# A change to a kernel

A Trainium2 kernel in Tile. Each change is traced through the code before it is run; then its result is given, and at the end why.

## The inputs

From the reference program:

~~~python
D_MODEL = 1024
BATCH = 1
SEQ = 1024
DEPTH = 1
D_MIX = D_MODEL
D_POOL = D_MIX // 2
D_LRU = D_MIX - D_POOL
POOL_WINDOWS = (2, 4, 8, 16)
N_POOL_GROUPS = len(POOL_WINDOWS)
POOL_GROUP_WIDTH = D_POOL // N_POOL_GROUPS
LRU_HEADS = 8
LRU_BLOCK = D_LRU // LRU_HEADS
CONV_WIDTH = 4
LRU_C = 8.0
D_FF = 4 * D_MODEL
PLE_DIM = 256
RMS_EPS = 1e-6
D_IN_PROJ = D_POOL + D_LRU + D_LRU
MIX_WIDTH = D_MODEL
ATTN_WIDTH = MIX_WIDTH // 2
SSM_WIDTH = MIX_WIDTH - ATTN_WIDTH
HEAD_DIM = 64
N_HEADS = ATTN_WIDTH // HEAD_DIM
DILATED_BRANCHES = ((128, 1), (512, 4), (2048, 16))
BLOCK = 128
SSM_GROUP = 16
N_SSM_GROUPS = SSM_WIDTH // SSM_GROUP
STATE_DIM = 64
D_FF_2 = 2816
IN_WIDTH = 3 * ATTN_WIDTH + SSM_WIDTH
NORM_EPS = 1e-6
DT_MIN = 1e-3
DT_MAX = 1e-1
_drawn_inputs = setup_inputs
def setup_inputs(seed=0):
    out = dict(first_inputs(seed))
    for name, value in second_inputs(seed + 1).items():
        if name != "x":
            out[name + "_2"] = value
    return out
def setup_inputs(seed=0):
    import zlib
    import numpy as np
    out = dict(_drawn_inputs(seed))
    spreads = {}
    factors = {'pool_b': 5.984,
     'conv_b': 5.14,
     'gate_a_b': 62.697,
     'gate_x_b': 43.799,
     'norm_ple_g': 8.0,
     'b_ple_gate': 64.0,
     'a_re_2': 200.0,
     'b_glu_2': 25.201,
     'ffn2_post_g_2': 3.535,
     'a_im_2': 35.368,
     'log_dt_2': 42.384,
     'b_re_2': 48.152,
     'b_im_2': 49.736,
     'c_re_2': 48.632,
     'c_im_2': 49.256}
    for name, (base, spread) in spreads.items():
        noise = np.random.default_rng([zlib.crc32(name.encode()), seed]).standard_normal(out[name].shape)
        drawn = base * np.exp(spread * noise) if base else spread * noise
        out[name] = __import__('jax').numpy.asarray(drawn.astype(out[name].dtype))
    for name, factor in factors.items():
        out[name] = (out[name] * factor).astype(out[name].dtype)
    return out
~~~

## The kernel

This version passes the check below. Parts that the changes do not touch are left out, as marked.

~~~python
from contextlib import ExitStack
import numpy as np
import concourse.bass as bass
import concourse.bacc as bacc
import concourse.tile as tile
from concourse import mybir
from concourse.bass_utils import run_bass_kernel_spmd
from concourse.masks import make_identity
F32 = mybir.dt.float32
F32R = mybir.dt.float32r
I32 = mybir.dt.int32
AF = mybir.ActivationFunctionType
ALU = mybir.AluOpType
PSUM = bass.MemoryType.PSUM
DRAM = bass.MemoryType.DRAM
P = 128
S = 1024
D = 1024
NT = S // P
H = 512
EPS = 1e-6
WINDOWS = (2, 4, 8, 16)
NEG = -1.0e30
NW = 5
NF = 22
LN2_HI, LN2_LO = 0.693359375, -2.12194440e-4
MAGIC = 12582912.0
VECS = (("norm_mix_g", 8), ("norm_mlp_g", 8), ("norm_ple_g", 8), ("ffn1_pre_g_2", 8), ("mix_pre_g_2", 8),
        ("ffn2_pre_g_2", 8), ("pool_b", 4), ("pool_scale", 4), ("conv_w", 16), ("conv_b", 4),
        ("gate_a_b", 4), ("gate_x_b", 4), ("lru_L", 4), ("b_glu_2", 4))
COL = {}
for _name, _n in VECS:
    COL[_name] = sum(COL_N for _, COL_N in VECS[: len(COL)])
NVEC = sum(n for _, n in VECS)
def up_pieces(w, starts):
    k = w.shape[0] // P
    return np.stack([w[:, c : c + P].reshape(k, P, P).transpose(1, 0, 2).reshape(P, k * P) for c in starts])
def half_pieces(w, c0):
    return np.stack([w[r : r + 256, c0 : c0 + H].reshape(2, P, H).transpose(1, 0, 2).reshape(P, 2 * H)
                     for r in range(0, w.shape[0], 256)])
def row_pieces(w):
    return w.reshape(-1, P, D)
def layout(a):
    a = {k: np.asarray(v) for k, v in a.items()}
    z = {}
    z["x"] = a["x"].reshape(S, D)
    z["vecs"] = np.concatenate([a[n].reshape(k, P) for n, k in VECS])
    z["rows"] = np.stack([a[n].reshape(D) for n in ("b_ple_gate", "norm_final_g", "ffn1_post_g_2", "mix_post_g_2",
                                                    "ffn2_post_g_2")])
    z["w_in"] = up_pieces(a["w_in"][0], range(0, 1536, P))
    z["w_out"] = row_pieces(a["w_out"][0])
    bd = np.zeros((P, 2, 4, P), np.float32)
    for n, name in enumerate(("gate_a_w", "gate_x_w")):
        for h in range(8):
            o = (h % 2) * 64
            bd[o : o + 64, n, h // 2, o : o + 64] = a[name][0, h]
    z["gates"] = bd.reshape(P, D)
    z["pool_w"] = a["pool_w"][0].transpose(1, 0, 2).reshape(P, H)
    z["w_up"] = up_pieces(a["w_up"][0], range(0, 4096, P))
    z["w_down"] = row_pieces(a["w_down"][0])
    z["pT"] = np.ascontiguousarray(a["p"][0, 0].T)
    z["w_proj"] = np.concatenate([half_pieces(a["w_ple_proj"][0], c) for c in (0, H)])
    z["w_gate"] = np.concatenate([half_pieces(a["w_ple_gate"][0], c) for c in (0, H)])
    for n in (1, 2):
        z["f%d_in" % n] = up_pieces(a["ffn%d_w_in_2" % n][0], range(0, 5632, P))
        z["f%d_out" % n] = row_pieces(a["ffn%d_w_out_2" % n][0])
    w = a["w_mix_in_2"][0]
    z["w_qk"] = up_pieces(w, [o + P * j for j in range(4) for o in (0, 512)])
    z["w_u"] = half_pieces(w, 1536)
    z["w_v"] = half_pieces(w, 1024)
    z["w_glu"] = up_pieces(a["w_glu_2"][0], range(0, 512, P))
    z["w_mo"] = row_pieces(a["w_mix_out_2"][0])
    dup = lambda v: np.concatenate([v, v], 0)
    z["s5a"] = np.concatenate([dup(a["a_re_2"][0].T), dup(a["a_im_2"][0].T),
                               np.broadcast_to(a["log_dt_2"][0], (P, 32))], 1)
    gp = lambda n, order: a[n][0].transpose(order).reshape(64, 512)
    br, bi = gp("b_re_2", (1, 0, 2)), gp("b_im_2", (1, 0, 2))
    cr, ci = gp("c_re_2", (2, 0, 1)), gp("c_im_2", (2, 0, 1))
    z["s5w"] = np.stack([np.concatenate([np.concatenate(v, 0) for v in w], 1)
                         for w in (((br, bi), (bi, br)), ((cr, ci), (ci, cr)))])
    z["s5d"] = np.ascontiguousarray(a["d_skip_2"][0].reshape(32, 16).T)
    dist = np.arange(P)[:, None] + 896 - np.arange(1024)[None, :]
    cnt = (dist <= 128) * 1 + ((dist % 4 == 0) & (dist <= 512)) * 1 + (dist % 16 == 0) * 1
    cnt = np.where(dist >= 0, cnt, 0)
    lnc = np.where(cnt > 0, np.log(np.maximum(cnt, 1)), NEG)
    z["bias"] = np.stack([-(2.0 ** -(h + 1)) * dist + lnc for h in range(8)]).astype(np.float32)
    return z
class Model:
    def __init__(self, ctx, tc, a, out):
        self.tc, self.nc, self.a, self.out = tc, tc.nc, a, out
        pool = lambda n, b, **k: ctx.enter_context(tc.tile_pool(name=n, bufs=b, **k))
        self.pc = pool("c", 1)
        self.pu = pool("u", 24)
        self.pw = pool("w", NW)
        self.pr = pool("r", 4)
        self.pt = pool("t", 5)
        self.psm = pool("sm", 8)
        self.pd = pool("d", 1, space=DRAM)
        self.ps = pool("ps", 8, space=PSUM)
    def u(self, name, dt=F32, shape=None, tag="u"):
        n = {"u": 24, "x": 8, "s": 4, "g": 1}[tag]
        return self.pu.tile(shape or [P, D], dt, name=name, tag=tag, bufs=n)
    def tmp(self, name, shape=None, dt=F32):
        return self.pt.tile(shape or [P, H], dt, name=name, tag="t")
    def sm(self, name, n=1):
        return self.psm.tile([P, n], F32, name=name, tag="s%d" % n, bufs=8 if n < 16 else 1)
    def bank(self, name="b"):
        return self.ps.tile([P, H], F32, name=name, tag="b")
    def consts(self):
        nc, a = self.nc, self.a
        self.idn = self.pc.tile([P, P], F32, name="idn")
        make_identity(nc, self.idn)
        self.mh = self.pc.tile([P, 1], F32, name="mh")
        nc.vector.memset(self.mh, -0.5)
        raw = self.tmp("vraw", [NVEC, P])
        nc.sync.dma_start(out=raw, in_=a["vecs"])
        pp = self.bank()
        nc.tensor.transpose(pp[:, :NVEC], raw, self.idn[:NVEC, :NVEC])
        self.cv = self.pc.tile([P, NVEC], F32, name="cv")
        nc.vector.tensor_copy(self.cv, pp[:, :NVEC])
    def c(self, name, k=0):
        j = COL[name] + k
        return self.cv[:, j : j + 1]
    def raw(self, src, shape=None, name="raw"):
        r = self.pr.tile([P] + (shape or [D]), F32, name=name, tag="raw")
        self.nc.sync.dma_start(out=r, in_=src)
        return r
    def plan(self):
        a = self.a
        q = []
        def add(name, which, k=None):
            for j in which:
                q.append((a[name][j], k))
        add("w_in", (4, 5, 8, 9, 6, 7, 10, 11, 2, 3, 0, 1), 8)
        add("w_out", (4, 5, 6, 7, 2, 3, 0, 1))
        for j in range(17):
            if j < 16:
                add("w_up", (2 * j, 2 * j + 1), 8)
            if j > 0:
                add("w_down", (2 * j - 2, 2 * j - 1))
        for n in range(2):
            add("w_proj", (n,), 2)
            add("w_gate", range(4 * n, 4 * n + 4), 2)
        def ffn(n):
            for j in range(NF // 2):
                for f in (2 * j, 2 * j + 1):
                    add("f%d_in" % n, (f, NF + f), 8)
                if 0 < j < NF // 2 - 1:
                    add("f%d_out" % n, (2 * j - 2, 2 * j - 1))
            add("f%d_out" % n, range(NF - 4, NF))
        ffn(1)
        add("w_qk", (0, 1), 8)
        add("w_u", range(4), 2)
        add("w_qk", range(2, 8), 8)
        add("w_v", range(4), 2)
        add("w_glu", range(4), 4)
        add("w_mo", (4, 5, 6, 7, 0, 1, 2, 3))
        ffn(2)
        self.queue, self.ahead, self.at = q, [], 0
    def fetch(self, src, k):
        nc = self.nc
        n = src.shape[-1]
        r = self.raw(src, [n])
        shape = [P, k, n // k] if k else [P, n]
        h = self.pw.tile(shape, F32R, name="wh", tag="wh")
        l = self.pw.tile(shape, F32R, name="wl", tag="wl")
        if k:
            r = r.rearrange("p (k f) -> p k f", k=k)
        nc.scalar.activation(h, r, AF.Copy)
        nc.gpsimd.tensor_tensor(l, r, h.bitcast(F32), op=ALU.subtract)
        return h, l
    def prefetch(self, n):
        while self.at < len(self.queue) and len(self.ahead) < n:
            self.ahead.append(self.fetch(*self.queue[self.at]))
            self.at += 1
    def take(self, m):
        self.prefetch(m)
        r, self.ahead = self.ahead[:m], self.ahead[m:]
        self.prefetch(NW - m)
        return r
    def rstd(self, src):
        nc = self.nc
        ss = self.sm("ss")
        junk = self.tmp("junk", [P, D], mybir.dt.bfloat16)
        nc.scalar.activation(junk, src, AF.Square, accum_out=ss)
        v = self.sm("v")
        nc.vector.tensor_scalar(out=v, in0=ss, scalar1=1.0 / D, scalar2=EPS, op0=ALU.mult, op1=ALU.add)
        r = self.sm("r")
        nc.gpsimd.tensor_tensor(r, v, self.mh, op=ALU.pow)
        return r
    def norm(self, src):
        nc = self.nc
        ss = self.sm("ss")
        xs = self.u("xs", tag="s")
        nc.scalar.activation(xs, src, AF.Square, accum_out=ss)
        v = self.sm("v")
        nc.vector.tensor_scalar(out=v, in0=ss, scalar1=1.0 / D, scalar2=EPS, op0=ALU.mult, op1=ALU.add)
        r = self.sm("r")
        nc.gpsimd.tensor_tensor(r, v, self.mh, op=ALU.pow)
        nc.vector.tensor_scalar(out=xs, in0=src, scalar1=r, scalar2=None, op0=ALU.mult)
        return xs
    def new_z(self, whole=False):
        if whole:
            f = [[self.u("zf", F32R) for _ in range(8)] for _ in range(2)]
            return lambda m, k, sl: f[m][k][:, sl]
        h = [[], []]
        def get(m, k, sl):
            n = sl.start // H
            if not h[n]:
                h[n] += [self.u("z", F32R, [P, 2, H]) for _ in range(8)]
            return h[n][k][:, m, slice(sl.start - n * H, sl.stop - n * H, sl.step)]
        return get
    def z_half(self, z, half, xs, gain):
        nc = self.nc
        sl = slice(half * H, half * H + H)
        for k in range(8):
            pp = self.bank()
            for q in range(4):
                nc.tensor.transpose(pp[:, q * P : (q + 1) * P], xs[q][:, k * P : (k + 1) * P], self.idn)
            g = self.c(gain, k)
            zh = z(0, k, sl)
            nc.scalar.activation(zh, pp, AF.Copy, scale=g)
            nc.vector.scalar_tensor_tensor(out=z(1, k, sl), in0=pp, scalar=g, in1=zh.bitcast(F32),
                                           op0=ALU.mult, op1=ALU.subtract)
    def norm_all(self, X, gain):
        z = self.new_z()
        for half in range(2):
            self.z_half(z, half, [self.norm(X[half * 4 + q]) for q in range(4)], gain)
        return z
    def ups(self, pieces, z, first=False):
        nc = self.nc
        nk = pieces[0][0].shape[1]
        def mm(pp, w, m, k, n, st, sp):
            nc.tensor.matmul(pp[n], w[:, k, :], z(m, k, slice(n * H, n * H + H)), start=st, stop=sp)
        if first:
            res = [[None, None] for _ in pieces]
            for n in range(2):
                for r, (wh, wl) in zip(res, pieces):
                    r[n] = self.bank()
                    for k in range(nk):
                        mm(r, wh, 0, k, n, k == 0, False)
                        mm(r, wh, 1, k, n, False, False)
                        mm(r, wl, 0, k, n, False, k == nk - 1)
            return res
        res = []
        for wh, wl in pieces:
            pp = [self.bank(), self.bank()]
            for k in range(nk):
                for n in range(2):
                    mm(pp, wh, 0, k, n, k == 0, False)
                for n in range(2):
                    mm(pp, wh, 1, k, n, False, False)
                for n in range(2):
                    mm(pp, wl, 0, k, n, False, k == nk - 1)
            res.append(pp)
        return res
    def down(self, hs, ws, X, init=False, done=None):
        nc = self.nc
        nf = len(hs)
        for t in range(NT):
            pp = [self.bank(), self.bank()]
            ts = slice(t * P, (t + 1) * P)
            for f in range(nf):
                hh, hl = hs[f]
                wh, wl = ws[f]
                for w in (wh, wl):
                    for n in range(2):
                        nc.tensor.matmul(pp[n], hh[:, ts], w[:, n * H : (n + 1) * H],
                                         start=f == 0 and w is wh, stop=False)
                for n in range(2):
                    nc.tensor.matmul(pp[n], hl[:, ts], wh[:, n * H : (n + 1) * H],
                                     start=False, stop=f == nf - 1)
            for n in range(2):
                sl = slice(n * H, n * H + H)
                if init:
                    nc.scalar.activation(X[t][:, sl], pp[n], AF.Copy)
                else:
                    nc.vector.tensor_tensor(X[t][:, sl], pp[n], X[t][:, sl], op=ALU.add)
            if done:
                done(t)
    def pool_in(self, g, pp):
        nc = self.nc
        w = WINDOWS[g]
        u = self.u("pu", tag="s")
        for n in range(2):
            nc.scalar.activation(u[:, n * H : (n + 1) * H], pp[n], AF.Copy)
        s, sh = u, 1
        while sh < w:
# ... lines 289 to 293 left out
        nc.vector.scalar_tensor_tensor(out=d[:, w - 1 :], in0=s[:, w - 1 :], scalar=1.0 / w,
                                       in1=u[:, w - 1 :], op0=ALU.mult, op1=ALU.subtract)
        e = self.sm("pe", 16)
        nc.vector.tensor_tensor(e[:, : w - 1], s[:, : w - 1], self.cnt[:, : w - 1], op=ALU.mult)
        nc.vector.tensor_tensor(d[:, : w - 1], e[:, : w - 1], u[:, : w - 1], op=ALU.subtract)
        return d
    def pool_out(self, g, d):
        nc = self.nc
        hi, lo = self.u("yh", F32R), self.u("yl", F32R)
        for n in range(2):
            sl = slice(n * H, n * H + H)
            q = self.bank()
            nc.tensor.matmul(q, self.pw_sb[:, g, :], d[:, sl], start=True, stop=True)
            y = self.tmp("py")
            nc.vector.tensor_scalar(out=y, in0=q, scalar1=self.c("pool_b", g), scalar2=self.c("pool_scale", g),
                                    op0=ALU.add, op1=ALU.mult)
            nc.scalar.activation(hi[:, sl], y, AF.Copy)
            nc.vector.tensor_tensor(lo[:, sl], y, hi.bitcast(F32)[:, sl], op=ALU.subtract)
        return hi, lo
    def lru_in(self, j, pp, pg):
        nc = self.nc
        u, xb = self.u("lu", tag="x"), self.u("xb", tag="s")
        for n in range(2):
            sl = slice(n * H, n * H + H)
            nc.scalar.activation(u[:, sl], pp[n], AF.Copy)
        nc.vector.tensor_scalar(out=xb, in0=u, scalar1=self.c("conv_w", 12 + j), scalar2=self.c("conv_b", j),
                                op0=ALU.mult, op1=ALU.add)
# ... lines 321 to 328 left out
    def lru_gates(self, st):
        nc = self.nc
        for s in st:
            j, xb = s["j"], s["xb"]
            r, i = s["r"], s["i"] = self.u("lr"), self.u("li")
            for n in range(2):
                sl = slice(n * H, n * H + H)
                for wt, bias, o in ((self.bda, "gate_a_b", r), (self.bdx, "gate_x_b", i)):
                    q = self.bank()
                    nc.tensor.matmul(q, wt[:, j, :], xb[:, sl], start=True, stop=True)
                    nc.scalar.activation(o[:, sl], q, AF.Sigmoid, bias=self.c(bias, j))
    def lru_out(self, st):
        nc = self.nc
        for s in st:
# ... lines 343 to 345 left out
            nc.scalar.activation(th, r, AF.Tanh, scale=self.nc8[:, j : j + 1])
            nc.gpsimd.tensor_tensor(s["i"], s["i"], s["xb"], op=ALU.mult)
            nc.vector.tensor_tensor(r, av, av, op=ALU.mult)
            nc.vector.scalar_tensor_tensor(out=th, in0=r, scalar=1.0, in1=th, op0=ALU.add, op1=ALU.mult)
# ... lines 350 to 352 left out
        for s in st:
# ... lines 354 to 357 left out
            nc.vector.tensor_tensor(th, th, s["gl"], op=ALU.mult)
            res.append(self.hilo(th))
        return res
    def mix_consts(self):
# ... lines 362 to 367 left out
        self.cnt = self.pc.tile([P, 16], F32, name="cnt")
        for t in range(15):
            nc.gpsimd.memset(self.cnt[:, t : t + 1], 1.0 / (t + 1))
        L = self.cv[:, COL["lru_L"] : COL["lru_L"] + 4]
        t = [self.pc.tile([P, 4], F32, name="ls%d" % k) for k in range(5)]
# ... lines 373 to 384 left out
        self.c8 = self.pc.tile([P, 4], F32, name="c8")
        self.nc8 = self.pc.tile([P, 4], F32, name="nc8")
        nc.vector.scalar_tensor_tensor(out=self.c8, in0=t[3], scalar=-16.0, in1=t[4], op0=ALU.mult, op1=ALU.add)
        nc.vector.tensor_scalar(out=self.nc8, in0=self.c8, scalar1=-1.0, scalar2=None, op0=ALU.mult)
    def mixer1(self):
        nc, a = self.nc, self.a
        X = [self.u("X", tag="x") for _ in range(NT)]
        for t in range(NT):
            nc.sync.dma_start(out=X[t], in_=a["x"][t * P : (t + 1) * P, :])
            if t == 3:
                self.prefetch(2)
        z = self.new_z()
        for half in range(2):
            self.z_half(z, half, [self.norm(X[half * 4 + q]) for q in range(4)], "norm_mix_g")
        y = {}
        st = []
        for jj in range(2):
            ul = self.ups(self.take(2), z, first=jj == 0)
            if jj == 0:
                self.mix_consts()
            else:
                self.lru_gates(st)
            ug = self.ups(self.take(2), z)
            st = [self.lru_in(2 * jj + f, ul[f], ug[f]) for f in range(2)]
            if jj == 0:
                st0 = st
            else:
                y[4], y[5] = self.lru_out(st0)
        u1 = [self.pool_in(2 + f, pp) for f, pp in enumerate(self.ups(self.take(2), z))]
        self.lru_gates(st)
        u0 = [self.pool_in(f, pp) for f, pp in enumerate(self.ups(self.take(2), z))]
        y[6], y[7] = self.lru_out(st)
        X = [self.u("X", tag="x") for _ in range(NT)]
        self.down([y[4], y[5]], self.take(2), X, init=True)
        y[3], y[2] = self.pool_out(3, u1[1]), self.pool_out(2, u1[0])
        y[1], y[0] = self.pool_out(1, u0[1]), self.pool_out(0, u0[0])
        for k in (6, 2):
            self.down([y[k], y[k + 1]], self.take(2), X)
        def residual(t):
            r = self.raw(a["x"][t * P : (t + 1) * P, :], name="xr")
            nc.gpsimd.tensor_tensor(X[t], X[t], r, op=ALU.add)
        self.down([y[0], y[1]], self.take(2), X, done=residual)
        return X
    def relu2(self, pp):
        nc = self.nc
        hh, hl = self.u("hh", F32R), self.u("hl", F32R)
        for n in range(2):
            sl = slice(n * H, n * H + H)
            r = self.tmp("r")
            nc.scalar.activation(r, pp[n], AF.Relu)
            nc.vector.tensor_tensor(r, r, r, op=ALU.mult)
            nc.scalar.activation(hh[:, sl], r, AF.Copy)
            nc.vector.tensor_tensor(hl[:, sl], r, hh.bitcast(F32)[:, sl], op=ALU.subtract)
        return hh, hl
    def mlp(self, X, aside={}):
        z = self.norm_all(X, "norm_mlp_g")
        prev = None
        for j in range(16):
            ups = self.ups(self.take(2), z, first=j == 0)
            hs = [self.relu2(pp) for pp in ups]
            if prev:
                self.down(prev, self.take(2), X)
            if j in aside:
                aside[j]()
            prev = hs
        self.down(prev, self.take(2), X)
    def ple(self, X, done=None):
        nc, a = self.nc, self.a
        pth = [self.u("pth", F32R) for _ in range(2)]
        ptl = [self.u("ptl", F32R) for _ in range(2)]
        for k in range(2):
            pt = self.raw(a["pT"][k * P : (k + 1) * P, :])
            nc.scalar.activation(pth[k], pt, AF.Copy)
            nc.gpsimd.tensor_tensor(ptl[k], pt, pth[k].bitcast(F32), op=ALU.subtract)
        gb = self.bcast(a["rows"][0], "bple")
        for n in range(2):
            (wh, wl), = self.take(1)
            pj = []
            for t in range(NT):
                ts = slice(t * P, (t + 1) * P)
                pp = self.bank()
                for k in range(2):
                    nc.tensor.matmul(pp, pth[k][:, ts], wh[:, k, :], start=k == 0, stop=False)
                    nc.tensor.matmul(pp, pth[k][:, ts], wl[:, k, :], start=False, stop=False)
                    nc.tensor.matmul(pp, ptl[k][:, ts], wh[:, k, :], start=False, stop=k == 1)
                if t % 2 == 0:
                    pj2 = self.u("pj", shape=[P, 2, H])
                nc.scalar.activation(pj2[:, t % 2, :], pp, AF.Copy)
                pj.append(pj2[:, t % 2, :])
            if n == 0:
                z = self.norm_all(X, "norm_ple_g")
            ws = self.take(4)
            sl = slice(n * H, n * H + H)
            for t in range(NT):
                ts = slice(t * P, (t + 1) * P)
                pp = self.bank()
                self.tokmm(pp, z, ts, ws)
                s = self.tmp("sg")
                nc.vector.tensor_tensor(s, pp, gb[:, sl], op=ALU.add)
                nc.scalar.activation(s, s, AF.Sigmoid)
                nc.gpsimd.tensor_tensor(s, s, pj[t], op=ALU.mult)
                nc.vector.tensor_tensor(X[t][:, sl], X[t][:, sl], s, op=ALU.add)
                if n == 1 and done:
                    done(t)
    def tokmm(self, pp, z, ts, ws):
        nc = self.nc
        for k in range(8):
            wh, wl = ws[k // 2]
            zh, zl = z(0, k, ts), z(1, k, ts)
            nc.tensor.matmul(pp, zh, wh[:, k % 2, :], start=k == 0, stop=False)
            nc.tensor.matmul(pp, zh, wl[:, k % 2, :], start=False, stop=False)
            nc.tensor.matmul(pp, zl, wh[:, k % 2, :], start=False, stop=k == 7)
    def bcast(self, v, name):
        t = self.u(name, tag="g")
        self.nc.sync.dma_start(out=t, in_=v.partition_broadcast(P))
        return t
    def spill(self, name):
        return [self.pd.tile([P, D], F32, name="%s%d" % (name, t), tag="%s%d" % (name, t)) for t in range(NT)]
    def enter2(self, X):
        nc = self.nc
        self.xd = self.spill("xa")
        gf, xs = [], []
        z = self.new_z()
        def done(t):
            if t == 0:
                gf.append(self.raw(self.a["rows"][1].partition_broadcast(P), name="gfin"))
            r = self.rstd(X[t])
            nc.vector.scalar_tensor_tensor(out=X[t], in0=X[t], scalar=r, in1=gf[0], op0=ALU.mult, op1=ALU.mult)
            nc.sync.dma_start(out=self.xd[t], in_=X[t])
            xs.append(self.norm(X[t]))
            if t % 4 == 3:
                self.z_half(z, t // 4, xs[t - 3 : t + 1], "ffn1_pre_g_2")
        return done, z
    def residual(self, Y, t, G, xin, xout):
        nc = self.nc
        x = self.raw(xin[t], name="xr")
        r = self.rstd(Y[t])
        nc.vector.scalar_tensor_tensor(out=Y[t], in0=Y[t], scalar=r, in1=G, op0=ALU.mult, op1=ALU.mult)
        nc.vector.tensor_tensor(x, x, Y[t], op=ALU.add)
        nc.sync.dma_start(out=xout[t], in_=x)
        return x
    def swiglu(self, pg, pu):
        nc = self.nc
        hh, hl = self.u("hh", F32R), self.u("hl", F32R)
        for n in range(2):
            sl = slice(n * H, n * H + H)
            s = self.tmp("sw")
            nc.scalar.activation(s, pg[n], AF.Silu)
            nc.vector.tensor_tensor(s, s, pu[n], op=ALU.mult)
            nc.scalar.activation(hh[:, sl], s, AF.Copy)
            nc.vector.tensor_tensor(hl[:, sl], s, hh.bitcast(F32)[:, sl], op=ALU.subtract)
        return hh, hl
    def ffn(self, z, done):
        Y = [self.u("Y", tag="x") for _ in range(NT)]
        prev = []
        nj = NF // 2
        for j in range(nj):
            hs = []
            for f in range(2):
                pg, pu = self.ups(self.take(2), z, first=j == 0)
                hs.append(self.swiglu(pg, pu))
            if 0 < j < nj - 1:
                self.down(prev, self.take(2), Y, init=j == 1)
                prev = []
            prev += hs
        self.down(prev, self.take(4), Y, done=lambda t: done(Y, t))
    def half_scale(self, row, name):
        g = self.bcast(self.a["rows"][row], name)
        self.nc.scalar.activation(g, g, AF.Copy, scale=0.5)
        return g
    def exp_acc(self, x, n, nw):
        v = self.nc.vector
        T = lambda k: self.sv[:, n + k * nw : n + (k + 1) * nw]
# ... lines 558 to 560 left out
        v.tensor_scalar(out=a, in0=a, scalar1=MAGIC, scalar2=None, op0=ALU.add)
        v.tensor_scalar(out=a, in0=a, scalar1=MAGIC, scalar2=None, op0=ALU.subtract)
        v.scalar_tensor_tensor(out=r, in0=a, scalar=-LN2_HI, in1=r, op0=ALU.mult, op1=ALU.add)
        v.scalar_tensor_tensor(out=r, in0=a, scalar=-LN2_LO, in1=r, op0=ALU.mult, op1=ALU.add)
# ... lines 565 to 572 left out
        v.tensor_tensor(s2, p, s1, op=ALU.add)
        v.tensor_scalar(out=s1, in0=s1, scalar1=1.0, scalar2=None, op0=ALU.subtract)
        v.tensor_tensor(p, p, s1, op=ALU.add)
        return p, s2
    def s5_small(self):
# ... lines 578 to 581 left out
        par = self.psm.tile([P, 96], F32, name="s5a", tag="s5a", bufs=1)
        nc.sync.dma_start(out=par, in_=a["s5a"])
        are, aim, ldt = par[:, 0:32], par[:, 32:64], par[:, 64:96]
        small = lambda name, n=32: self.psm.tile([P, n], F32, name=name, tag=name, bufs=1)
        _, dt = self.exp_acc(ldt, 0, 32)
# ... lines 587 to 599 left out
        v.tensor_scalar(out=n, in0=n, scalar1=MAGIC, scalar2=None, op0=ALU.add)
        v.tensor_scalar(out=n, in0=n, scalar1=MAGIC, scalar2=None, op0=ALU.subtract)
        left = 2 * np.pi
        for bits in (5, 13, 21, None):
            c = left if bits is None else np.floor(left * 2.0 ** bits) / 2.0 ** bits
            left -= c
            v.scalar_tensor_tensor(out=ang, in0=n, scalar=-float(c), in1=ang, op0=ALU.mult, op1=ALU.add)
# ... lines 607 to 628 left out
        for d in range(1, 8):
            o, q = slice(32 * d + 32, 32 * d + 64), slice(32 * d, 32 * d + 32)
            v.tensor_tensor(t1, pr[:, q], pr[:, 32:64], op=ALU.mult)
            v.tensor_tensor(t2, pi[:, q], pi[:, 32:64], op=ALU.mult)
            v.tensor_tensor(pr[:, o], t1, t2, op=ALU.subtract)
            v.tensor_tensor(t1, pr[:, q], pi[:, 32:64], op=ALU.mult)
            v.tensor_tensor(t2, pi[:, q], pr[:, 32:64], op=ALU.mult)
            v.tensor_tensor(pi[:, o], t1, t2, op=ALU.add)
        fr, fi, den = cm1, cs, sv2[:, 960:992]
        v.tensor_tensor(t1, are, are, op=ALU.mult)
# ... lines 639 to 641 left out
        v.tensor_tensor(t1, nr, are, op=ALU.mult)
# ... lines 643 to 645 left out
        v.tensor_tensor(t1, ni, are, op=ALU.mult)
# ... lines 647 to 666 left out
        self.sxy = self.pd.tile([P, 4, 512], F32, name="sxy", tag="sxy")
        nc.sync.dma_start(out=self.sxy[:, 0:2, :], in_=xb)
        nc.sync.dma_start(out=self.sxy[:, 2:4, :], in_=xc)
        self.sd = [self.pd.tile([4, P, D], F32, name="s5_%d" % e, tag="s5_%d" % e) for e in range(8)]
        dsk = self.psm.tile([16, 32], F32, name="dsk", tag="dsk", bufs=1)
        nc.sync.dma_start(out=dsk, in_=a["s5d"])
        self.dsk = dsk
    def s5_eighth(self, e):
# ... lines 675 to 677 left out
        xy = self.psm.tile([P, 4, 64], F32, name="xy", tag="xy", bufs=1)
# ... lines 679 to 681 left out
        def power(t, d0):
            t = t.rearrange("p (d g) -> p g d", g=32)[:, gs, d0 : d0 + 8]
            return t.unsqueeze(3).broadcast_to([P, 4, 8, 16])
        f4 = lambda t: t.rearrange("p (g d c) -> p g d c", g=4, c=16)
        def combine(t, p0, a, b, op):
            x = self.tmp("s5e")
            nc.vector.tensor_tensor(f4(t), over(a), power(self.pwr, p0), op=ALU.mult)
            nc.gpsimd.tensor_tensor(f4(x), over(b), power(self.pwi, p0), op=ALU.mult)
            nc.vector.tensor_tensor(t, t, x, op=op)
# ... lines 691 to 693 left out
        pp = self.bank()
# ... lines 695 to 707 left out
        pp = self.bank()
# ... lines 709 to 738 left out
        nc.sync.dma_start(out=dr[3], in_=cs.rearrange("p a g c -> p (a g c)"))
    def s5_u(self, z, ws):
        nc = self.nc
        self.ut = [self.u("ut", shape=[P, 8, 8, 16]) for _ in range(4)]
# ... lines 743 to 752 left out
    def s5_main(self, e, Y):
        nc = self.nc
        L = []
# ... lines 756 to 762 left out
        B, C, MU, T = L
        U = MU[:, 1, :]
        ut = self.ut[e // 2].rearrange("p g d c -> p (g d c)")
        w = self.u("s5t", shape=[P, 2, H])
        pp = self.bank()
# ... lines 768 to 782 left out
        G = B.rearrange("p a (g c) -> p a g c", g=4)
# ... lines 784 to 787 left out
        pp = self.bank()
# ... lines 789 to 796 left out
    def s5_out(self, Y):
        nc = self.nc
        yt = self.u("yt")
        y3 = yt.rearrange("p (c t) -> p t c", t=8)
        for n in range(2):
            pp = self.bank()
            for k in range(4):
                nc.tensor.transpose(pp[:, k * P : (k + 1) * P],
                                    Y[:, 4 * n + k].rearrange("p g c -> p (g c)"), self.idn)
            nc.vector.tensor_copy(y3[:, 4 * n : 4 * n + 4, :], pp.rearrange("p (t c) -> p t c", t=4))
        return yt
    def hilo(self, t, tag="u"):
        hi, lo = self.u("hi", F32R, tag=tag), self.u("lo", F32R, tag=tag)
        self.nc.scalar.activation(hi, t, AF.Copy)
        self.nc.gpsimd.tensor_tensor(lo, t, hi.bitcast(F32), op=ALU.subtract)
        return hi, lo
    def glu(self, ys):
        nc = self.nc
        self.ssm = [self.pd.tile([P, S], F32, name="ssm%d" % k, tag="ssm%d" % k) for k in range(4)]
        y2 = [self.hilo(y) for y in ys]
        z = lambda m, k, sl: y2[k][m][:, sl]
        for j in range(2):
            ups = self.ups(self.take(2), z)
            for f in range(2):
# ... lines 821 to 826 left out
                nc.sync.dma_start(out=self.ssm[k], in_=ys[k])
    def qk(self, z, pieces, tag, first=False):
        nc = self.nc
        res = []
        for pp, scale in zip(self.ups(pieces, z, first=first), (0.125, 1.0)):
            t = self.u("qk", tag=tag)
            for n in range(2):
                nc.scalar.activation(t[:, n * H : n * H + H], pp[n], AF.Copy, scale=scale)
            res.append(t)
        return res
    def v_proj(self, z, ws):
        nc = self.nc
        self.V = []
        for t in range(NT):
            pp = self.bank()
            self.tokmm(pp, z, slice(t * P, (t + 1) * P), ws)
            if t % 2 == 0:
                v2 = self.u("v", tag="x", shape=[P, 2, 8, 64])
                self.V.append(v2)
            nc.scalar.activation(v2[:, t % 2], pp.rearrange("p (h e) -> p h e", h=8), AF.Copy)
    def heads_in(self, q, k):
        nc = self.nc
        kl = self.u("kl", F32R)
        res = []
        for a in range(2):
            me, other = slice(64 * a, 64 * a + 64), slice(64 - 64 * a, 128 - 64 * a)
            qq, kd = self.u("qq", F32R), self.u("kd", F32R)
            nc.scalar.activation(qq[me], q[me], AF.Copy)
            nc.scalar.activation(kd[me], k[me], AF.Copy)
            nc.scalar.activation(kd[other], k[me], AF.Copy)
            nc.gpsimd.tensor_tensor(qq[other], q[me], qq.bitcast(F32)[me], op=ALU.subtract)
            nc.gpsimd.tensor_tensor(kl[me], k[me], kd.bitcast(F32)[me], op=ALU.subtract)
            res.append((qq, kd, kl[me], me))
        return res
    def softmax(self, ops, bias, half):
        nc = self.nc
        qq, kd, kl, me = ops
        if half:
            ps = [self.u("P") for _ in range(4)]
        else:
            two = [self.u("P", shape=[P, 2, H]) for _ in range(2)]
            ps = [two[c // 2][:, c % 2] for c in range(4)]
        mx, den = self.sm("mx", 8), self.sm("den", 4)
        for c, p in enumerate(ps):
            qb = 4 * half + c
            w = (qb + 1) * P
            o = 896 - qb * P
            cuts = [0, w] if w <= H else ([0, 384, w] if w < 896 else [0, H, w])
            init = -3.0e38
            for n, (k0, k1) in enumerate(zip(cuts, cuts[1:])):
                pp = self.bank()[:, : k1 - k0]
                qs = slice(qb * P, (qb + 1) * P)
                nc.tensor.matmul(pp, qq[:, qs], kd[:, k0:k1], start=True, stop=False)
                nc.tensor.matmul(pp, qq[me, qs], kl[:, k0:k1], start=False, stop=True)
                m = mx[:, c : c + 1] if n == len(cuts) - 2 else mx[:, 4 + c : 5 + c]
                nc.vector.tensor_tensor_reduce(out=p[:, k0:k1], in0=pp, in1=bias[:, o + k0 : o + k1], scale=1.0,
                                               scalar=init, op0=ALU.add, op1=ALU.max, accum_out=m)
                init = m
            nc.vector.tensor_scalar(out=mx[:, c : c + 1], in0=mx[:, c : c + 1], scalar1=-1.0, scalar2=None,
                                    op0=ALU.mult)
# ... lines 887 to 889 left out
        return ps
    def values(self, h, ps, half, at):
        nc = self.nc
        po = self.bank("po")
        me = slice(64 * (h % 2), 64 * (h % 2) + 64)
        last = 4 * half + 3
        for kt in range(last + 1):
            c0 = max(0, kt - 4 * half)
            sl = slice(c0 * P, H)
            pp = self.bank()
            for c in range(c0, 4):
                nc.tensor.transpose(pp[:, c * P : (c + 1) * P], ps[c][:, kt * P : (kt + 1) * P], self.idn)
            pt = self.tmp("pt")
            if kt % 2:
                nc.vector.tensor_copy(pt[:, sl], pp[:, sl])
            else:
                nc.scalar.activation(pt[:, sl], pp[:, sl], AF.Copy)
            nc.tensor.matmul(po[me, sl], self.V[kt // 2][:, kt % 2, h, :], pt[:, sl], start=kt == 0, stop=kt == last)
        nc.scalar.activation(at[me, half * H : half * H + H], po[me], AF.Copy)
    def attention(self, qk):
        at, late = [], []
        ops = [self.heads_in(*qk[0])]
        for j in range(4):
            at.append(self.u("at"))
            for a in range(2):
                h = 2 * j + a
                bias = self.raw(self.a["bias"][h], name="bias")
                if a == 0 and j < 3:
                    ops.append(self.heads_in(*qk[j + 1]))
                for half in range(2):
                    ps = self.softmax(ops[j][a], bias, half)
                    late.append((h, ps, half, at[j]))
                    if len(late) > 2:
                        self.values(*late.pop(0))
# ... lines 924 to 926 left out
    def mixer2(self, z, done, dbg=False):
        nc = self.nc
        qk = [self.qk(z, self.take(2), "s", first=True)]
        self.s5_u(z, self.take(4))
        ys = []
        for q in range(4):
            Y = self.u("s5y", shape=[P, 8, 8, 16])
            for e in (2 * q, 2 * q + 1):
                self.s5_main(e, Y)
            ys.append(self.s5_out(Y))
            if q == 1:
                qk.append(self.qk(z, self.take(2), "s"))
        for j in range(2):
            qk.append(self.qk(z, self.take(2), "x"))
        self.v_proj(z, self.take(4))
        self.glu(ys)
        at = self.attention(qk)
        parts = [self.hilo(self.raw(y)) for y in self.ssm] + at
        if dbg:
            for n, (hi, lo) in enumerate(parts[4:] + parts[:4]):
                t = self.u("dbg")
                nc.vector.tensor_tensor(t, hi.bitcast(F32), lo.bitcast(F32), op=ALU.add)
                nc.sync.dma_start(out=self.out[n * P : (n + 1) * P, :], in_=t)
            return
        Y = [self.u("Y", tag="x") for _ in range(NT)]
        for j in range(4):
            self.down(parts[2 * j : 2 * j + 2], self.take(2), Y, init=j == 0,
                      done=(lambda t: done(Y, t)) if j == 3 else None)
    def seam(self, G, xin, xout, gain, whole=False):
        xs = []
        z = self.new_z(whole) if gain else None
        def done(Y, t):
            x = self.residual(Y, t, G, xin, xout)
            if gain:
                xs.append(self.norm(x))
                if t % 4 == 3:
                    self.z_half(z, t // 4, xs[t - 3 : t + 1], gain)
        return done, z
    def block2(self, z, upto):
        x0, x1, x2 = self.xd, self.spill("xb"), self.spill("xc")
        rows = lambda: [self.out[t * P : (t + 1) * P, :] for t in range(NT)]
        G = self.half_scale(2, "g1")
        last = upto == "f1"
        done, z2 = self.seam(G, x0, rows() if last else x1, None if last else "mix_pre_g_2", True)
        self.ffn(z, done)
        if last:
            return
        if upto == "as":
            return self.mixer2(z2, None, True)
        G = self.bcast(self.a["rows"][3], "g2")
        last = upto == "mix2"
        done, z = self.seam(G, x1, rows() if last else x2, None if last else "ffn2_pre_g_2")
        self.mixer2(z2, done)
        if last:
            return
        G = self.half_scale(4, "g3")
        self.ffn(z, self.seam(G, x2, rows(), None)[0])
    def dump(self, X):
        for t in range(NT):
            self.nc.sync.dma_start(out=self.out[t * P : (t + 1) * P, :], in_=X[t])
def build(tc, a, out, upto="all", skip=False):
    with ExitStack() as ctx:
        m = Model(ctx, tc, a, out)
        m.consts()
        m.plan()
        X = m.mixer1()
        if upto == "mix1":
            return m.dump(X)
        aside = {e + 3: (lambda e=e: m.s5_eighth(e)) for e in range(8)}
        aside[1] = m.s5_small
        m.mlp(X, aside)
        if upto == "mlp":
            return m.dump(X)
        if upto == "ple":
            m.ple(X)
            return m.dump(X)
        done, z = m.enter2(X)
        m.ple(X, done)
        m.block2(z, upto)
def kernel(**inputs):
    arrays = {"in_" + k: np.ascontiguousarray(v) for k, v in layout(inputs).items()}
    nc = bacc.Bacc("TRN2", target_bir_lowering=False, num_devices=1, dynamic_dma_scratch_size=1024)
    a = {k[3:]: nc.dram_tensor(k, v.shape, F32, kind="ExternalInput").ap() for k, v in arrays.items()}
    out = nc.dram_tensor("out", (1, S, D), F32, kind="ExternalOutput").ap()
    with tile.TileContext(nc) as tc:
        build(tc, a, out[0])
    r = run_bass_kernel_spmd(nc, [arrays], core_ids=[0])
    return r.results[0]["out"]
~~~

## The check

Each version is built for the chip and then run in the instruction-level simulator with its race detector on. The run must end, and the outputs must be finite and agree with the reference within bounds. A version can fail by a data race, a semaphore race, a deadlock, NaN or inf, wrong values, a read of memory that it has not written, or a refusal by the build. The simulator fills memory that was never written with NaN and refuses most reads of bytes that still belong to an earlier tile. Tile gives a tile its slot at its first write; tiles of one tag take their slots in the order in which the code first writes them, while other ready work may be reordered; a deadlock over slots is found when the kernel is built.

## Change 1, to the kernel above

~~~diff
--- before.py
+++ after.py
@@ -133,11 +133,11 @@
                 q.append((a[name][j], k))
         add("w_in", (4, 5, 8, 9, 6, 7, 10, 11, 2, 3, 0, 1), 8)
         add("w_out", (4, 5, 6, 7, 2, 3, 0, 1))
-        for j in range(17):
-            if j < 16:
-                add("w_up", (2 * j, 2 * j + 1), 8)
-            if j > 0:
+        for j in range(16):
+            add("w_up", (2 * j, 2 * j + 1), 8)
+            if 0 < j < 15:
                 add("w_down", (2 * j - 2, 2 * j - 1))
+        add("w_down", range(28, 32))
         for n in range(2):
             add("w_proj", (n,), 2)
             add("w_gate", range(4 * n, 4 * n + 4), 2)
@@ -222,11 +222,16 @@
             nc.scalar.activation(zh, pp, AF.Copy, scale=g)
             nc.vector.scalar_tensor_tensor(out=z(1, k, sl), in0=pp, scalar=g, in1=zh.bitcast(F32),
                                            op0=ALU.mult, op1=ALU.subtract)
-    def norm_all(self, X, gain):
+    def follow(self, X, gain, before=None):
+        xs = []
         z = self.new_z()
-        for half in range(2):
-            self.z_half(z, half, [self.norm(X[half * 4 + q]) for q in range(4)], gain)
-        return z
+        def done(t):
+            if before:
+                before(X, t)
+            xs.append(self.norm(X[t]))
+            if t % 4 == 3:
+                self.z_half(z, t // 4, xs[t - 3 : t + 1], gain)
+        return done, z
     def ups(self, pieces, z, first=False):
         nc = self.nc
         nk = pieces[0][0].shape[1]
@@ -418,13 +423,13 @@
         self.down([y[4], y[5]], self.take(2), X, init=True)
         y[3], y[2] = self.pool_out(3, u1[1]), self.pool_out(2, u1[0])
         y[1], y[0] = self.pool_out(1, u0[1]), self.pool_out(0, u0[0])
-        for k in (6, 2):
-            self.down([y[k], y[k + 1]], self.take(2), X)
-        def residual(t):
+        self.down([y[6], y[7]], self.take(2), X)
+        def residual(X, t):
             r = self.raw(a["x"][t * P : (t + 1) * P, :], name="xr")
             nc.gpsimd.tensor_tensor(X[t], X[t], r, op=ALU.add)
-        self.down([y[0], y[1]], self.take(2), X, done=residual)
-        return X
+        done, z = self.follow(X, "norm_mlp_g", residual)
+        self.down([y[k] for k in (2, 3, 0, 1)], self.take(4), X, done=done)
+        return X, z
     def relu2(self, pp):
         nc = self.nc
         hh, hl = self.u("hh", F32R), self.u("hl", F32R)
@@ -436,49 +441,50 @@
             nc.scalar.activation(hh[:, sl], r, AF.Copy)
             nc.vector.tensor_tensor(hl[:, sl], r, hh.bitcast(F32)[:, sl], op=ALU.subtract)
         return hh, hl
-    def mlp(self, X, aside={}):
-        z = self.norm_all(X, "norm_mlp_g")
-        prev = None
+    def mlp(self, X, z, aside={}):
+        prev = []
         for j in range(16):
             ups = self.ups(self.take(2), z, first=j == 0)
             hs = [self.relu2(pp) for pp in ups]
-            if prev:
+            if 0 < j < 15:
                 self.down(prev, self.take(2), X)
+                prev = []
             if j in aside:
                 aside[j]()
-            prev = hs
-        self.down(prev, self.take(2), X)
-    def ple(self, X, done=None):
+            prev += hs
+        self.ple_in()
+        done, z = self.follow(X, "norm_ple_g")
+        self.down(prev, self.take(4), X, done=done)
+        return z
+    def ple_in(self):
+        nc = self.nc
+        self.pt_ = []
+        for k in range(2):
+            hi, lo = self.u("pth", F32R, tag="s"), self.u("ptl", F32R, tag="s")
+            pt = self.raw(self.a["pT"][k * P : (k + 1) * P, :])
+            nc.scalar.activation(hi, pt, AF.Copy)
+            nc.gpsimd.tensor_tensor(lo, pt, hi.bitcast(F32), op=ALU.subtract)
+            self.pt_.append((hi, lo))
+    def ple(self, X, z, done=None):
         nc, a = self.nc, self.a
-        pth = [self.u("pth", F32R) for _ in range(2)]
-        ptl = [self.u("ptl", F32R) for _ in range(2)]
-        for k in range(2):
-            pt = self.raw(a["pT"][k * P : (k + 1) * P, :])
-            nc.scalar.activation(pth[k], pt, AF.Copy)
-            nc.gpsimd.tensor_tensor(ptl[k], pt, pth[k].bitcast(F32), op=ALU.subtract)
         gb = self.bcast(a["rows"][0], "bple")
         for n in range(2):
+            sl = slice(n * H, n * H + H)
             (wh, wl), = self.take(1)
             pj = []
             for t in range(NT):
                 ts = slice(t * P, (t + 1) * P)
                 pp = self.bank()
-                for k in range(2):
-                    nc.tensor.matmul(pp, pth[k][:, ts], wh[:, k, :], start=k == 0, stop=False)
-                    nc.tensor.matmul(pp, pth[k][:, ts], wl[:, k, :], start=False, stop=False)
-                    nc.tensor.matmul(pp, ptl[k][:, ts], wh[:, k, :], start=False, stop=k == 1)
+                for k, (hi, lo) in enumerate(self.pt_):
+                    nc.tensor.matmul(pp, hi[:, ts], wh[:, k, :], start=k == 0, stop=False)
+                    nc.tensor.matmul(pp, hi[:, ts], wl[:, k, :], start=False, stop=False)
+                    nc.tensor.matmul(pp, lo[:, ts], wh[:, k, :], start=False, stop=k == 1)
                 if t % 2 == 0:
                     pj2 = self.u("pj", shape=[P, 2, H])
                 nc.scalar.activation(pj2[:, t % 2, :], pp, AF.Copy)
                 pj.append(pj2[:, t % 2, :])
-            if n == 0:
-                z = self.norm_all(X, "norm_ple_g")
             ws = self.take(4)
-            sl = slice(n * H, n * H + H)
-            for t in range(NT):
-                ts = slice(t * P, (t + 1) * P)
-                pp = self.bank()
-                self.tokmm(pp, z, ts, ws)
+            def gate(t, pp):
                 s = self.tmp("sg")
                 nc.vector.tensor_tensor(s, pp, gb[:, sl], op=ALU.add)
                 nc.scalar.activation(s, s, AF.Sigmoid)
@@ -486,9 +492,21 @@
                 nc.vector.tensor_tensor(X[t][:, sl], X[t][:, sl], s, op=ALU.add)
                 if n == 1 and done:
                     done(t)
-    def tokmm(self, pp, z, ts, ws):
-        nc = self.nc
-        for k in range(8):
+            tile_at = lambda t: slice(t * P, (t + 1) * P)
+            for t in range(4 if n == 0 else NT):
+                pp = self.bank()
+                self.tokmm(pp, z, tile_at(t), ws)
+                gate(t, pp)
+            if n == 0:
+                pp = [self.bank() for _ in range(4)]
+                for m in range(4):
+                    for t in range(4):
+                        self.tokmm(pp[t], z, tile_at(4 + t), ws, range(2 * m, 2 * m + 2))
+                for t in range(4):
+                    gate(4 + t, pp[t])
+    def tokmm(self, pp, z, ts, ws, ks=range(8)):
+        nc = self.nc
+        for k in ks:
             wh, wl = ws[k // 2]
             zh, zl = z(0, k, ts), z(1, k, ts)
             nc.tensor.matmul(pp, zh, wh[:, k % 2, :], start=k == 0, stop=False)
@@ -520,7 +538,7 @@
         x = self.raw(xin[t], name="xr")
         r = self.rstd(Y[t])
         nc.vector.scalar_tensor_tensor(out=Y[t], in0=Y[t], scalar=r, in1=G, op0=ALU.mult, op1=ALU.mult)
-        nc.vector.tensor_tensor(x, x, Y[t], op=ALU.add)
+        nc.gpsimd.tensor_tensor(x, x, Y[t], op=ALU.add)
         nc.sync.dma_start(out=xout[t], in_=x)
         return x
     def swiglu(self, pg, pu):
@@ -949,9 +967,9 @@
                 nc.sync.dma_start(out=self.out[n * P : (n + 1) * P, :], in_=t)
             return
         Y = [self.u("Y", tag="x") for _ in range(NT)]
-        for j in range(4):
-            self.down(parts[2 * j : 2 * j + 2], self.take(2), Y, init=j == 0,
-                      done=(lambda t: done(Y, t)) if j == 3 else None)
+        for j in range(2):
+            self.down(parts[2 * j : 2 * j + 2], self.take(2), Y, init=j == 0)
+        self.down(parts[4:], self.take(4), Y, done=lambda t: done(Y, t))
     def seam(self, G, xin, xout, gain, whole=False):
         xs = []
         z = self.new_z(whole) if gain else None
@@ -989,20 +1007,20 @@
         m = Model(ctx, tc, a, out)
         m.consts()
         m.plan()
-        X = m.mixer1()
+        X, z = m.mixer1()
         if upto == "mix1":
             return m.dump(X)
         aside = {e + 3: (lambda e=e: m.s5_eighth(e)) for e in range(8)}
         aside[1] = m.s5_small
-        m.mlp(X, aside)
+        z = m.mlp(X, z, aside)
         if upto == "mlp":
             return m.dump(X)
         if upto == "ple":
-            m.ple(X)
+            m.ple(X, z)
             return m.dump(X)
-        done, z = m.enter2(X)
-        m.ple(X, done)
-        m.block2(z, upto)
+        done, z2 = m.enter2(X)
+        m.ple(X, z, done)
+        m.block2(z2, upto)
 def kernel(**inputs):
     arrays = {"in_" + k: np.ascontiguousarray(v) for k, v in layout(inputs).items()}
     nc = bacc.Bacc("TRN2", target_bir_lowering=False, num_devices=1, dynamic_dma_scratch_size=1024)
~~~

### Trace

1. The hunks, in order.
 - plan: `w_up` is queued 16 times, `w_down` in pairs for 0 < j < 15, then 28..31. Tags raw, wh and wl.
 - `norm_all` becomes `follow`, whose `done(t)` norms X[t] (tag "s") and calls `z_half` at t=3 and t=7 (tag "u", banks "b").
 - mixer1: the last two calls of `down`, of two pairs each, become one four-piece `down` with `take(4)`; it returns X and z.
 - mlp: the last two downs merge into one with four pieces. `ple_in` is called before it, and `follow` supplies `done`.
 - ple_in: four F32R [P, D] tiles move from tag "u" to tag "s".
 - ple: the projection reads `self.pt_`. At n=0, tokens 4..7 run over four banks, with k in groups of two; `tokmm` gains `ks`.
 - residual: the add moves from Vector to GpSimd.
 - mixer2: three calls of `down`, the last with four pieces.
 - build: z is threaded through, and enter2's z is renamed z2.

2. Does the weight queue match the takes in mlp? j=0 takes `w_up` 0,1 and no down. j=1 takes `w_up` 2,3 and `w_down` 0,1, with prev holding the hs of j=0. Then `prev = []` and `prev += hs`. j=14 takes `w_up` 28,29 and `w_down` 26,27 against the hs of j=13. j=15 takes `w_up` 30,31 and no down, and prev grows to the hs of 14 and 15, four pairs. `take(4)` gets `w_down` 28..31. The order agrees with `add("w_down", range(28, 32))`.

3. Do wh and wl keep to NW = 5? After a `take(2)` there are 3 ahead. `take(4)` fetches one more, whose slot comes from the preceding ups, already written in the code. It leaves 4 in use and prefetches `NW - m` = 1, giving 5. The next `take(2)` fetches one more after the four-piece down has been emitted. In mixer1, `w_out` order (4,5),(6,7),(2,3,0,1) matches y[4],y[5], then y[6],y[7], then `(2, 3, 0, 1)`. Closed.

4. "u" slots at the end of mixer1: the last down holds 4 y entries × 2 = 8 tiles. `z_half` for half 0 first writes 8 more at t=3, and half 1 writes 8 at t=7, making 24. The old z was last read by the ups before, and y[4..7] by the earlier downs. Is "s" free there? The d tiles' tag is in the left-out lines, but pool_out has consumed all d before the last down. The xb tiles end with lru_out. Then xs uses four slots for t=0..3, `z_half` reads all four, and t=4..7 reuse them. Residual names each X[t] with a raw tile before `self.norm(X[t])`, so the norm sees the added input. Closed.

5. "s" slots at the end of mlp. The count comes from `n = {"u": 24, "x": 8, "s": 4, "g": 1}[tag]`, which the diff does not change. `ple_in` runs `hi, lo = self.u("pth", F32R, tag="s"), self.u("ptl", F32R, tag="s")` for k=0 and k=1. First writes in code order:
 - pth0 by `nc.scalar.activation(hi, pt, AF.Copy)`: slot 1.
 - ptl0 by the GpSimd subtract: slot 2.
 - pth1: slot 3.
 - ptl1: slot 4.
 All four slots are now taken by tiles kept in `self.pt_`.

6. Who reads those four last? `ple` does: `nc.tensor.matmul(pp, hi[:, ts], wh[:, k, :], ...)` for n=0, t=0..7 and again for n=1, t=0..7. The last reader of each tile is at n=1, t=7. A slot is freed only after all accessors of its tile, so none of the four comes free before the second projection ends.

7. What asks for a fifth "s" tile first? After `self.ple_in()` comes `done, z = self.follow(X, "norm_ple_g")` and `self.down(prev, self.take(4), X, done=done)`. At t=0, `done` calls `self.norm(X[0])`, which has `xs = self.u("xs", tag="s")`, first written by `nc.scalar.activation(xs, src, AF.Square, accum_out=ss)`. This is the fifth tile of a tag with four slots, and it waits for pth0.

8. Can the scheduler pull the projection matmuls ahead and so free pth0? They write banks from `self.bank()`, tag "b", 8 slots, first written in code order. The banks of `z_half` at t=3 come earlier in the code than every projection bank of `ple`, and their first write is `nc.tensor.transpose(..., xs[q][:, k * P : (k + 1) * P], self.idn)`, which needs xs. With xs[0] unwritten those banks are never first written, so no projection bank can be.

9. Would a looser bank order help? The release also needs the n=1 projection. Its banks follow those of `self.tokmm(pp, z, tile_at(t), ws)` at n=0, which read z, itself made from xs. Also, pj at n=1 (4 more "u" tiles) comes in code order after the z tiles. So xs[0] → slot of pth0 → n=1 projection → banks and "u" tiles after z → xs[0] is a cycle by several routes.

10. Might something shorten the life of the `pt_` tiles, or give them another pool? `u` uses `self.pu.tile(..., tag=tag, bufs=n)` for every tag, so "s" is one set of 4 whatever the dtype or name. In the earlier code pth and ptl were in "u", and norm_all had all 4 "s" slots. No copy out of `pt_` exists. The cycle stands.

11. The remaining places. "u" in mlp: prev 8 plus new z 16 is 24 at t=7, after the last matmuls on the old z, so it fits. In ple, z 16 plus pj 4 at n=0 is 20. At n=1, z half 0 is released after token 3, before z2 half 0 needs 8 tiles.

12. tokmm over `range(2 * m, 2 * m + 2)`: m=0 holds k=0 with start, and m=3 holds k=7 with stop. The four groups lie in four banks, so no start clears another group's bits; the Trainium skill's PSUM page puts the zero region within one bank. `ws[k // 2]` gives piece m. Values agree.

13. residual on GpSimd: x, Y[t] are both SBUF, so the Trainium skill's PSUM rule for GpSimd is not touched. mixer2: `w_mo` (4,5),(6,7),(0,1,2,3) matches parts 0..1, 2..3, 4..7, with init on j=0. The last down holds 8 tiles plus z 16, again 24. attention's tail is left out, but the number of parts follows from the earlier four pairs.

14. Weighing: the queue order, indices, banks and "u" counts close. The "s" tag does not: four resident `pt_` tiles fill four slots, and the norm that must precede their last reader needs a fifth. It does not depend on timing, and the build looks for slot cycles, so it should come before any value is computed. The forecast is a deadlock over "s" slots at `self.norm(X[0])` in the last down of mlp.

Verdict before the run: it deadlocks (chance of passing: 3 in 100).

### Result

The version deadlocked.

~~~text
DeadlockException: Deadlock detected!
Tile g1_8632 (needed by I-8633, InstDMACopy from kernel.py::517) is waiting for a slot of tag 'g' of pool 'u' (bufs=1); all of that tag's slots are held by bple_7672.
Tile wh_7676 (needed by I-7678, InstActivation from kernel.py::169) is waiting for a slot of tag 'wh' (without tag= or offset=, a tile's tag is its name) of pool 'w' (bufs=5); all of that tag's slots are held by wh_6956, wh_7090, wh_7096, wh_7238, wh_7244.
Tile raw_7766 (needed by I-7767, InstDMACopy from kernel.py::126) is waiting for a slot of tag 'raw' (without tag= or offset=, a tile's tag is its name) of pool 'r' (bufs=4); all of that tag's slots are held by raw_7674, raw_7680, raw_7686, raw_7692.
Tile xs_7277 (needed by I-7278, InstActivation from kernel.py::195) is waiting for a slot of tag 's' of pool 'u' (bufs=4); all of that tag's slots are held by pth_7224, pth_7230, ptl_7225, ptl_7231.
If the tiles on a line above must be live at the same time, raise bufs= for their tag or give some of them another tag.
  line 1029, in kernel: with tile.TileContext(nc) as tc:
~~~

## Trying a fix

Steps 5 to 9 found it: `xs_7277` waits on tag "s", whose four slots hold `pth_7224`, `pth_7230`, `ptl_7225`, `ptl_7231`. A repair must leave "s" to the norms. Tag "u" suits: the old `pth` and `ptl` lived there beside 16 z and 4 `pj` tiles.

~~~diff
--- before.py
+++ after.py
@@ -461,5 +461,5 @@
         self.pt_ = []
         for k in range(2):
-            hi, lo = self.u("pth", F32R, tag="s"), self.u("ptl", F32R, tag="s")
+            hi, lo = self.u("pth", F32R), self.u("ptl", F32R)
             pt = self.raw(self.a["pT"][k * P : (k + 1) * P, :])
             nc.scalar.activation(hi, pt, AF.Copy)
~~~

The norms get all four "s" slots. In "u", 8 `prev` and 4 projection tiles plus z half 0 make 20; half 1 needs 28 only if `prev` stays, but its last reads, the matmuls of t=7, precede that half. Then 4 + 16 z + 4 `pj` fill 24 exactly, and the second `pj` set waits for gates emitted before it. The remaining risk is a later fault in ple or mixer2 that the deadlock hid. Chance of passing: 88 in 100.

The patched version passed the check.

The run confirms that four "s" slots for the norms, with the `pt_` tiles in "u", close the deadlock; the patched version was not run on a chip. The patch cures the fault for the check. The try's "A repair must leave "s" to the norms" is too strict: the message also offers a higher `bufs=` for the tag, which no run here tried. The patch gives up the move of `pth` and `ptl` to "s". At j=15, 16 z and 8 hs tiles fill "u", so `ple_in` writes only once old z tiles are released after the last `ups`.

## Why change 1 failed

The rule that decides is the stated check's: tiles of one tag are first written in code order, each taking its slot at that write. A tile never starts when every slot of its tag is held for a reader that itself waits, directly or through other slots, for that tile.

Before the change, the projection tiles lay in the 24 slots of "u", so the norms had "s" to themselves.

On a chip. The build stops while the instructions are being ordered, so no program exists and nothing reaches a chip.

The trace in hindsight. Steps 5 to 9 decided it, and they hold: four resident tiles in four slots, a last reader at n=1, t=7, a fifth tile in `self.norm(X[0])`, and the bank order that keeps the projection from running first. The message confirms the holders and the waiter by name.

The patched version settles, for the check, what steps 2, 3, 12 and 13 closed: queue order, wh/wl counts, grouped `tokmm` and the GpSimd add.

Step 3 is right in its count of five but loose about the calls: the slot for the piece that the `take(4)` of the merged `down` fetches comes from the preceding `ups` in mlp but from the preceding `down` in mixer1 and mixer2, and after mlp the next take is the `take(1)` of `ple`.

Step 4 leaned on left-out lines of `pool_in` for the d tiles' tag, and step 13 on the left-out tail of `attention`; the passing run is consistent with both. Step 11 counted "u" without the pt tiles, which is right for the failing version only.

To carry over. When tiles that live across a later phase are moved to another tag, list the tiles of that tag first written before their last reader, including per-token temporaries issued from a `done` callback. Check that each of them can take a slot whose earlier tile has a last reader that does not wait for it.
